# A change to a kernel

A Trainium2 kernel in raw Bass. Each change is traced through the code before it is run; then its result is given, and at the end why.

## The inputs

From the reference program:

~~~python
D_MODEL = 1024
BATCH = 1
SEQ = 256
DEPTH = 2
N_MIXERS = 2
N_RET_LAYERS = (DEPTH + N_MIXERS - 1) // N_MIXERS
N_SB_LAYERS = DEPTH // N_MIXERS
PLE_DIM = 256
D_FF = 2816
FFN_RES_WEIGHT = 0.5
RET_HEADS = 4
RET_DK = D_MODEL // RET_HEADS
RET_QK = RET_HEADS * RET_DK
RET_DV = 2 * RET_DK
RET_V = RET_HEADS * RET_DV
RET_IN = 2 * RET_QK + 2 * RET_V
RET_CHUNK = 128
ROPE_BASE = 10000.0
GN_EPS = 1e-5
SB_HEADS = 8
SB_DH = D_MODEL // SB_HEADS
SB_WIDTH = SB_HEADS * SB_DH
SB_IN = 3 * SB_WIDTH
SB_BLOCK = 128
N_NORMS = 8
RMS_EPS = 1e-6
CONV_WIDTH = D_MODEL
CONV_K = 3
N_HEADS = 16
HEAD_DIM = D_MODEL // N_HEADS
ATTN_WIDTH = N_HEADS * HEAD_DIM
MOBA_BLOCK = 256
MOBA_TOPK = 3
Q_CHUNK = 64
N_CONV_LAYERS = (DEPTH + 1) // 2
N_ATTN_LAYERS = DEPTH // 2
EPS = 1e-6
NEG = -1e30
_drawn_inputs = setup_inputs
def setup_inputs(seed=0):
    out = dict(first_inputs(seed))
    for name, value in second_inputs(seed + 1).items():
        if name != "x":
            out[name + "_2"] = value
    return out
def setup_inputs(seed=0):
    import zlib
    import numpy as np
    out = dict(_drawn_inputs(seed))
    spreads = {}
    factors = {'norm_g_2': 5.584, 'q_norm_g_2': 8.0, 'k_norm_g_2': 8.0}
    for name, (base, spread) in spreads.items():
        noise = np.random.default_rng([zlib.crc32(name.encode()), seed]).standard_normal(out[name].shape)
        drawn = base * np.exp(spread * noise) if base else spread * noise
        out[name] = __import__('jax').numpy.asarray(drawn.astype(out[name].dtype))
    for name, factor in factors.items():
        out[name] = (out[name] * factor).astype(out[name].dtype)
    return out
~~~

## The kernel

This version passes the check below. Parts that the changes do not touch are left out, as marked.

~~~python
from contextlib import ExitStack
import numpy as np
import concourse.bass as bass
from concourse import mybir
F32 = mybir.dt.float32
F32R = mybir.dt.float32r
I32 = mybir.dt.int32
ACT = mybir.ActivationFunctionType
ALU = mybir.AluOpType
AX_X = mybir.AxisListType.X
P = 128
SEQ = 256
NT = SEQ // P
D = 1024
DC = D // P
COLS = 512
SC = 2
RING = 8
RAW = 4
TURN_AHEAD = 2
BANKS = 4
F = 2816
FB = 256
FI = F // FB
FC = F // P
EPS = 1e-6
GN_EPS = 1e-5
RH, RDK, RDV = 4, 256, 512
SH, SDH = 8, 128
MH, MDH = 16, 64
TWO_PI = 2.0 * np.pi
UPAD = SEQ + 2
# ... lines 33 to 38 stand in the diff
SW_QK, SW_V, SW_QT, SW_KT, SW_HEAD = 0, 1024, 2048, 3072, 4096
SW_TRI, SW_ONES = 7168, 7296
CW_C, CW_X, CW_B, CW_Z, CW_U = 0, 1024, 2048, 3072, 4096
# ... lines 42 to 47 stand in the diff
_WIDTHS = [("ident", P), ("inv_freq", P), ("decay", RH * SEQ), ("tri", P), ("ones", P), ("dist", 384)]
# ... lines 49 to 54 left out
def constants():
# ... lines 56 to 64 left out
    for h in range(RH):
        log_gamma = np.log1p(-(2.0 ** (-5.0 - h)))
        rel = query - key
        decay.append(np.where(rel >= 0, np.exp(np.maximum(rel, 0) * log_gamma), 0.0) * RDK ** -0.5)
    put("decay", np.concatenate(decay, 1))
    put("tri", (r[:, None] >= r[None, :]))
    put("ones", 1.0)
# ... lines 72 to 88 stand in the diff
    ]
class Phase:
    def __init__(self, name, kind, n, per_block, act, dve):
        self.name, self.kind, self.n, self.per_block, self.act, self.dve = name, kind, n, per_block, act, dve
# ... lines 93 to 106 stand in the diff
                release[slot + s] = ("sums", group + 2 + (s - p.slots + 2) + 1)
            else:
                used += 1
                release[slot + s] = ("used", used)
        slot += p.slots
        group += p.groups
# ... lines 113 to 120 stand in the diff
def y_base(name):
    at = [n for n, _ in Y_WRITES].index(name)
    return sum(k for _, k in Y_WRITES[:at])
def two_pi_parts():
    parts, rest = [], TWO_PI
    for _ in range(3):
        e = 11 - int(np.floor(np.log2(abs(rest))))
        part = float(np.round(rest * 2.0 ** e) / 2.0 ** e)
# ... lines 129 to 131 left out
def reads_before(p, m, act):
# ... lines 133 to 135 left out
    order = list(PHASES.values())
    while back < 0:
        at = order.index(q)
# ... lines 139 to 147 left out
def build(nc, x, p_in, positions, norm_gains, ffn_w_gate, ffn_w_up, ffn_w_down, ret_w_in, ret_gn_gain,
          ret_w_out, sb_w_in, sb_w_out, ple_w_gate, ple_w_proj, norm_g_2, conv_w_in_2, conv_w_2,
          conv_w_out_2, attn_w_in_2, q_norm_g_2, k_norm_g_2, attn_w_out_2, consts, out):
    with ExitStack() as ctx:
        def sb(name, shape, dt=F32):
            return ctx.enter_context(nc.sbuf_tensor(name, shape, dt))
        def sem(name):
            return ctx.enter_context(nc.semaphore(name))
        raw = sb("raw", [P, RAW, SC, COLS])
        w_hi = sb("w_hi", [P, RING, SC, COLS], F32R)
        w_lo = sb("w_lo", [P, RING, SC, COLS], F32R)
        h = sb("h", [P, NT, D])
        x_both = sb("x_both", [P, DC, 2, SEQ], F32R)
        x_hi, x_lo = x_both[:, :, 0, :], x_both[:, :, 1, :]
        y_hi = sb("y_hi", [P, FC, SEQ], F32R)
        y_lo = sb("y_lo", [P, FC, SEQ], F32R)
        p_hi = sb("p_hi", [P, 2, SEQ], F32R)
        p_lo = sb("p_lo", [P, 2, SEQ], F32R)
        post_gain = sb("post_gain", [P, D])
        fg = sb("fg", [P, NT, 2, COLS])
        xg = sb("xg", [P, 2, COLS])
# ... lines 169 to 175 left out
        work = sb("work", [P, WORK])
        sums_all = ctx.enter_context(nc.psum_tensor("sums", [P, BANKS, COLS], F32))
        turn_all = ctx.enter_context(nc.psum_tensor("turn", [P, 4, COLS], F32))
        sums, turn = [sums_all[:, i, :] for i in range(BANKS)], [turn_all[:, i, :] for i in range(4)]
# ... lines 180 to 194 left out
        raw_loaded = [sem(f"raw_loaded{i}") for i in range(RAW)]
        hi_made, lo_made = sem("hi_made"), sem("lo_made")
        first_loaded, first_hi, first_lo = sem("first_loaded"), sem("first_hi"), sem("first_lo")
        slot_used, sums_done = sem("slot_used"), sem("sums_done")
# ... lines 199 to 208 left out
        xg_pair, x_hi_pair, x_lo_pair = sem("xg_pair"), sem("x_hi_pair"), sem("x_lo_pair")
        h_squared, r_in_made, r_post_made = sem("h_squared"), sem("r_in_made"), sem("r_post_made")
        pool_step = sem("pool_step")
        hid_turned = sem("hid_turned")
        r_turned, r_flat = sem("r_turned"), sem("r_flat")
        gate_added, gate_scaled, hid_made = sem("gate_added"), sem("gate_scaled"), sem("hid_made")
        y_hi_made, y_lo_made = sem("y_hi_made"), sem("y_lo_made")
# ... lines 216 to 221 stand in the diff
            "gn_step", "gate", "y", "y_step")}
        sbs = {n: sem("sb_" + n) for n in ("turned", "flat", "z", "log", "act_step", "plus", "cut", "loss_hi", "loss", "sums", "rem", "exp", "a", "o")}
        cv = {n: sem("cv_" + n) for n in ("mul", "turned", "flat", "step", "y", "pad")}
        mb = {n: sem("mb_" + n) for n in (
# ... lines 226 to 231 left out
        for name, (layer, j) in {"start": (0, 0), "down0": (0, 2), "ret_out": (0, 4), "down1": (0, 6),
                                 "ple_gate0": (1, 0), "down2": (1, 2), "sb_out": (1, 4), "down3": (1, 6)}.items():
# ... lines 234 to 236 left out
        post = {"down0": (0, 1, 0.5), "ret_out": (0, 3, 1.0), "down1": (0, 5, 0.5), "ple_gate0": (0, 7, 1.0),
                "down2": (1, 1, 0.5), "sb_out": (1, 3, 1.0), "down3": (1, 5, 0.5), "ple_gate1": (1, 7, 1.0)}
# ... lines 239 to 241 left out
        def pairs_made(b):
# ... lines 243 to 248 stand in the diff
                if kind == "used":
                    eng.wait_ge(slot_used, lin(value, 6, j))
                else:
                    eng.wait_ge(sums_done, lin(value, 4, j))
        sb_tri, sb_ones = [y_hi[:, :, :].rearrange("p c t -> p (c t)")[:, 16 * SEQ + lo:16 * SEQ + lo + P] for lo in (0, P)]
# ... lines 254 to 262 left out
        def mb_transposed(half):
            if half == 0:
                return work[:, MW_QT:MW_QT + 1024], work[:, MW_KT:MW_KT + 1024]
            rows = fg[:, :, :, :].rearrange("p t q n -> p (t q n)")
            return rows[:, 0:1024], rows[:, 1024:2048]
        def mb_values(half):
            rows = post_gain[:, :] if half else work[:, MW_V:MW_V + 1024]
            return rows.rearrange("p (t n) -> p t n", t=2)
        def mb_y_bank(half, i):
            if (half, i) == (0, 1):
                return sums[(PHASES["moba_out"].group0 + 3) % BANKS]
            return turn[0] if (half, i) == (1, 1) else turn[3]
        def mb_p_bank(hd):
            return turn[2 + hd % 2]
# ... lines 277 to 294 stand in the diff
                if k:
                    before = post_order[k - 1]
                    if before.startswith("ple"):
# ... lines 298 to 303 stand in the diff
                layer, half = f // 2, f % 2
                gate = ffn_w_gate[layer, half].rearrange("(c p) n -> p c n", p=P)
# ... lines 306 to 313 stand in the diff
                    load_x(1, 0)
                    for c, sign in enumerate((first_loaded, raw_loaded[0])):
                        sp.dma_start(raw[:, 0, c, 0:FB], gate[:, c, block]).then_inc(sign, 16)
                        sp.dma_start(raw[:, 0, c, FB:2 * FB], up[:, c, block]).then_inc(sign, 16)
# ... lines 318 to 323 left out
                else:
                    for s in range(4):
                        load_slot(ph.slot0 + s, parts(ph.slot0 + s, s, block))
                with sp.Fori(0, (FI - 1) // 2) as j:
# ... lines 328 to 340 stand in the diff
                    if b == 2 and between:
                        between()
                    for s in range(ph.per_block):
                        plain(ph.slot0 + b * ph.per_block + s, w, SC * s, col)
            def load_x(t, q):
                cols = slice(q * COLS, (q + 1) * COLS)
                sp.dma_start(h[:, t, cols], x[0, t * P:(t + 1) * P, cols]).then_inc(x_loaded[t][q], 16)
# ... lines 348 to 360 left out
            def ret_constants(hd):
# ... lines 362 to 367 left out
                sp.dma_start(work[:, RW_DECAY:RW_DECAY + SEQ], consts[:, c0:c0 + SEQ]).then_inc(decay_loaded, 16)
            for hd in range(RH):
                for s in range(4):
                    plain(ph.slot0 + 12 * hd + s, ret_w_in[0], SC * s, 2 * D + hd * RDV)
                if hd:
# ... lines 373 to 379 stand in the diff
            load_post("ret_out")
            out_weights("ret_out", ret_w_out[0], lambda: ret_constants(RH - 1))
            for layer in range(2):
                if layer:
                    ffn_weights(2)
                    sp.wait_ge(hid_turned, 3)
# ... lines 386 to 406 left out
        def _(pe):
            def products(bank, t, n, c0, hi, lo, first, last, sign, between=None):
                pe.wait_ge(lo_made, n + 1)
                rows = slice(t * P, (t + 1) * P)
                for c in range(SC):
                    a, b = hi[:, c0 + c, rows], lo[:, c0 + c, rows]
                    wh, wl = w_hi[:, n % RING, c, :], w_lo[:, n % RING, c, :]
                    pe.matmul(bank[:, :], a, wh, start=(first and c == 0), stop=False, skip_group_check=True)
                    pe.matmul(bank[:, :], a, wl, start=False, stop=False, skip_group_check=True)
                    mm = pe.matmul(bank[:, :], b, wh, start=False, stop=(last and c == SC - 1), skip_group_check=True)
                    if between and c == 0:
                        between()
                if sign is not None:
                    mm.then_inc(sign, 1)
# ... lines 421 to 506 left out
            def wait_bank(ph, m):
                pe.wait_ge(act_read, reads_before(ph, m, True))
                pe.wait_ge(dve_read, reads_before(ph, m, False))
# ... lines 510 to 533 left out
            def turn_h(b, t, parts=range(2)):
                for q in parts:
                    pe.wait_ge(h_new, 4 * (b - 1) + 2 * t + q + 1)
                    for c in range(4):
                        mm = pe.transpose(turn[2 * t + q][:, c * P:(c + 1) * P],
                                          h[:, t, (4 * q + c) * P:(4 * q + c + 1) * P], ident[:, :])
                    mm.then_inc(h_turned, 1)
# ... lines 541 to 549 left out
            def out_proj(name, b, hi, lo, waits, hooks):
                ph = PHASES[name]
                ws = ph.slots - ph.window
                opened = set()
                def part(s, t):
                    g = 2 * t + s % 2
                    if s < 2:
                        wait_bank(ph, g)
                    for key in (s, (s, t)):
                        if key in waits:
                            waits[key]()
                    last = s >= ph.slots - 2
                    sign = sums_done if last else (slot_used if t == 1 else None)
                    if b is None and (s, t) == (ph.slots - 3, 1):
                        sign = tail_part
                    if b is None and (s, t) == (ph.slots - 1, 1):
                        products_by_halves(t, ph.slot0 + s, SC * (s // 2), hi, lo)
                        return
                    products(sums[(ph.group0 + g) % BANKS], t, ph.slot0 + s, SC * (s // 2), hi, lo,
                             g not in opened, last, sign)
                    opened.add(g)
                for s in range(ws):
                    for t in range(NT):
                        part(s, t)
                        if (s, t) in hooks:
                            hooks[s, t]()
                    if s in hooks:
                        hooks[s]()
                for s in range(ws, ph.slots):
                    part(s, 0)
                for s in range(ws, ph.slots):
# ... lines 581 to 586 stand in the diff
                        mm = pe.transpose(turn[0][:, c * SEQ + t * P:c * SEQ + (t + 1) * P],
                                          work[:, HW_HID + t * FB + c * P:HW_HID + t * FB + (c + 1) * P], ident[:, :])
                mm.then_inc(hid_turned, 1)
            def pair_products(banks, n0, s0, j=None):
                pe.wait_ge(hi_made, lin(n0 + 2, RING, j))
# ... lines 592 to 598 left out
                for s in (s0, s0 + 1):
                    for fc in range(4):
                        for c in range(SC):
                            mm = pe.matmul(banks[:, fc, 0:SEQ], w_lo[:, (n0 + s - s0) % RING, c, fc * P:(fc + 1) * P],
# ... lines 603 to 608 left out
            def ffn(f, b):
# ... lines 610 to 642 left out
                def last_hidden():
                    pe.wait_ge(dve_read, ph.dve0 + 2 * FI)
                    turn_hidden()
                    if f == 0:
                        pe.wait_ge(g2_loaded, 16 * 6)
                        pe.transpose(turn[1][:, 0:42], work[0:42, GW:GW + P], ident[0:42, 0:42]).then_inc(gains_turned, 1)
                    if f % 2:
                        pe.wait_ge(p_loaded, 32 * (f // 2 + 1))
                        for c in range(2):
                            for t in range(NT):
                                mm = pe.transpose(turn[1][:, c * SEQ + t * P:c * SEQ + (t + 1) * P],
                                                  work[:, 1024 + 256 * t + c * P:1024 + 256 * t + (c + 1) * P], ident[:, :])
# ... lines 655 to 663 stand in the diff
                    pe.matmul(turn[3][:, 0:P], constant, constant, start=True, stop=True)
# ... lines 665 to 676 left out
            def ret_turn_r(b):
                pe.wait_ge(r_in_made, 2 * b + 2)
                for t in range(NT):
                    mm = pe.transpose(turn[3][:, t * P:(t + 1) * P], r_in[:, t:t + 1].to_broadcast([P, P]), ident[:, :])
# ... lines 681 to 917 left out
        def _(pool):
            pool.memset(neg_half[:, :], -0.5).then_inc(const_made, 1)
            pool.wait_ge(const_made, 1)
            step = [0]
            def rsqrt(dst, src, tmp, scale, eps, sign):
                k = src.shape[-1]
                pool.tensor_scalar(tmp, src, scale, eps, ALU.mult, ALU.add).then_inc(pool_step, 1)
                step[0] += 1
                pool.wait_ge(pool_step, step[0])
                pool.tensor_tensor(dst, tmp, neg_half[:, 0:k], ALU.pow).then_inc(sign, 1)
# ... lines 928 to 937 stand in the diff
            def norm_post(name, t):
# ... lines 939 to 988 left out
        def _(act):
            split_next = [0]
            junk_written = []
            def squared(sem, value):
                if junk_written:
# ... lines 994 to 1003 stand in the diff
                    split_next[0] += 1
            def x_part(b, t, between=None):
                def high(lo, hi):
                    rows = xg[:, lo // 4, (lo % 4) * P:(lo % 4 + hi - lo) * P].rearrange("p (c t) -> p c t", c=hi - lo)
# ... lines 1008 to 1024 left out
            def squares(name, t):
                ph = PHASES[name]
                for n in range(2):
                    act.wait_ge(sums_done, ph.group0 + 2 * t + n + 1)
# ... lines 1029 to 1040 stand in the diff
                split_to(base + ph.slots + 4)
                if b is not None:
                    x_part(b, 0)
                if read:
# ... lines 1045 to 1064 left out
            def ffn(f, b):
# ... lines 1066 to 1070 left out
                def hidden_hi():
                    act.wait_ge(hid_turned, f + 1)
                    act.activation(y_hi[:, FC - 2:FC, :], turn[0][:, :].rearrange("p (c t) -> p c t", c=2),
                                   ACT.Copy).then_inc(y_hi_made, 1)
                def block_silu(k, j):
                    act.wait_ge(gate_scaled, lin((FI - 1) * f + k + 1, 2, j))
                    act.activation(work[:, HW_GATE:HW_GATE + 512], work[:, HW_GATE:HW_GATE + 512], ACT.Silu).then_inc(act_read, 2)
# ... lines 1078 to 1084 stand in the diff
                    silu(t)
                act.wait_ge(r_turned, f + 1)
                act.activation(work[:, HW_R:HW_R + SEQ], turn[3][:, 0:SEQ], ACT.Copy).then_inc(r_flat, 1)
# ... lines 1088 to 1393 left out
        def _(dve):
            split_next = [0]
# ... lines 1396 to 1402 stand in the diff
                    split(split_next[0])
                    split_next[0] += 1
            def x_part(b, t, between=None):
                gain = pre_gain[boundaries[b]]
                def scale(lo, hi):
                    q, cols = lo // 4, slice((lo % 4) * P, (lo % 4 + hi - lo) * P)
# ... lines 1409 to 1411 left out
                def subtract(lo, hi):
                    rows = xg[:, lo // 4, (lo % 4) * P:(lo % 4 + hi - lo) * P].rearrange("p (c t) -> p c t", c=hi - lo)
# ... lines 1414 to 1447 left out
            def add_normed(name, b, t, ready):
                ready()
                dve.wait_ge(r_post_made, 2 * post_order.index(name) + t + 1)
                for q in range(2):
                    dve.scalar_tensor_tensor(out=h[:, t, q * COLS:(q + 1) * COLS], in0=fg[:, t, q, :],
                                             scalar=r_post[:, t:t + 1], in1=h[:, t, q * COLS:(q + 1) * COLS],
                                             op0=ALU.mult, op1=ALU.add).then_inc(h_new, 1)
            def out_phase(name, b, late, first, then):
                ph = PHASES[name]
                base, free = ph.slot0, ph.slot0 + ph.slots - ph.window + RING
# ... lines 1458 to 1463 stand in the diff
                split_to(base + ph.slots + 4)
                if b is not None:
# ... lines 1466 to 1471 stand in the diff
                          lambda t: add_normed(name, b, t, lambda: dve.wait_ge(dve_read, ph.dve0 + 2 * t + 2)))
# ... lines 1473 to 1491 left out
            def ffn(f, b):
# ... lines 1493 to 1501 left out
                def block_sums(k, j):
                    banks = (sums_all, turn_all)[k]
                    dve.wait_ge(sums_done, lin(ph.group0 + 2 * k + 4, 4, j))
                    for at, fc, sign, by in ((HW_GATE, 0, gate_added, 1), (HW_UP, 2, dve_read, 2)):
                        dve.tensor_reduce(work[:, at:at + 512].rearrange("p (c t) -> p c t", c=2),
                                          banks[:, fc:fc + 2, :].rearrange("p c (h t) -> p c t h", h=2), AX_X, ALU.add).then_inc(sign, by)
# ... lines 1508 to 1525 stand in the diff
                        split(n, j)
                        split(n + 1, j)
                        block_hidden(k, j)
# ... lines 1529 to 1534 stand in the diff
                    if f == 0:
# ... lines 1536 to 1543 left out
            def angles():
                dve.wait_ge(rope_loaded, 16 * 2)
                steps = [0]
                def step(ins):
# ... lines 1548 to 1645 left out
                dve.tensor_tensor(g, g, work[:, RW_GN:RW_GN + 512], ALU.mult).then_inc(mx["gate"], 1)
            def rows(hd, t):
                y = work[:, RW_Y + t * 512:RW_Y + (t + 1) * 512]
                dve.wait_ge(mx["gn_r"], 2 * hd + t + 1)
                if hd:
                    dve.wait_ge(mx["turned"], 2 * hd)
                dve.tensor_scalar(y, turn[3 - t][:, :], gn_mv[:, 2 * t:2 * t + 1], gn_r[:, t:t + 1],
                                  ALU.subtract, ALU.mult).then_inc(mx["y_step"], 1)
                counts["y"] += 1
                dve.wait_ge(mx["y_step"], counts["y"])
                dve.wait_ge(mx["gate"], 2 * hd + t + 1)
                dve.tensor_tensor(y, y, work[:, RW_G + t * 512:RW_G + (t + 1) * 512], ALU.mult).then_inc(mx["y"], 1)
# ... lines 1658 to 1769 left out
                            dve.tensor_scalar(y, u, tap, None, ALU.mult).then_inc(cv["step"], 1)
# ... lines 1771 to 1908 left out
def kernel(**inputs):
# ... lines 1910 to 1915 left out
    for name, a in named.items():
        arrays[f"in_{name}_dram"] = a
        args.append(nc.dram_tensor(f"in_{name}_dram", a.shape, mybir.dt.from_np(a.dtype), kind="ExternalInput").ap())
# ... lines 1919 to 1922 left out
~~~

## The check

Each version is built for the chip and then run in the instruction-level simulator with its race detector on. The run must end, and the outputs must be finite and agree with the reference within bounds. A version can fail by a data race, a semaphore race, a deadlock, NaN or inf, wrong values, a read of memory that it has not written, or a refusal by the build. The simulator fills memory that was never written with NaN and refuses most reads of bytes that still belong to an earlier tile.

## Change 1, to the kernel above

~~~diff
--- before.py
+++ after.py
@@ -33,6 +33,7 @@
 MAGIC = 1.5 * 2.0 ** 23
 HW_SILU, HW_HID, HW_P = 0, 512, 1024
 HW_GATE, HW_UP, HW_Y, HW_R = 5632, 6144, 6656, 8448
+HW_S, HW_X0, HW_X1, HW_RY = (5632, 0), 7680, 6656, 0
 EW_E, EW_S = 1536, 3584
 RW_QK, RW_COS, RW_QKT, RW_G = 0, 1024, 2048, 4096
 RW_P, RW_Y, RW_GN, RW_DECAY, RW_SIN, RW_R = 5120, 5504, 6528, 7040, 7296, 8320
@@ -42,6 +43,7 @@
 CW_Y = CW_U + 4 * UPAD
 MW_Q, MW_K, MW_V, MW_Z, MW_QT, MW_KT = 0, 1024, 2048, 3072, 4096, 5120
 MW_HEAD, MW_DIST, MW_SQ = 6144, 7680, 8064
+TW = 1536
 AW_FREQ, AW_ANGLE, AW_K, AW_KH, AW_POS, AW_POSF = 1536, 1792, 2048, 2304, 2816, 3072
 GW = 2688
 WORK = 8704
@@ -72,17 +74,50 @@
     own = np.where(r[None, :] <= r[:, None], r[:, None] - r[None, :], 1e32)
     put("dist", np.concatenate([own, P + r[:, None] - r[None, :], own], 1))
     return c
+PAIRS = {0: [(8, "spare")], 1: [(8, "work"), (6, "spare")], 2: [(8, "work"), (6, "spare")], 3: [(8, "work"), (6, "spare")]}
+T1, T3, T2, T4 = range(4)
+PAIR_BEFORE = [sum(len(PAIRS[g]) for g in range(f)) for f in range(4)]
+LOAD_STEPS = {f: {1: (0, 1), 2: (2, 3), 3: (4,), 4: (5,), 5: (6,), 6: (7,)} if len(PAIRS[f]) == 2 else {i: (i - 1,) for i in range(1, 5)}
+              for f in PAIRS}
+SUM_STEPS = {f: {4: (0,), 5: (1,), 6: (2,), 7: (3,), 8: (4, 5), 9: (6, 7)} if len(PAIRS[f]) == 2 else {i: (i - 6,) for i in range(6, 10)}
+             for f in PAIRS}
+def seven_order(f):
+    rows = [row for row, _ in PAIRS[f]]
+    paired = [r for row in rows for r in (row, row + 1)]
+    free = [r for r in range(FI - 1) if r not in paired]
+    def each(name):
+        return [(name, i) for i in range(len(rows))]
+    order = [(r, 1) for r in free[:6]] + each("p1") + [("p3", 0)] + each("p6")
+    order += [("p3", 1)] if len(rows) == 2 else [(free[6], 1)]
+    order += each("p7") + each("p2")
+    order += [] if len(rows) == 2 else [(free[7], 1)]
+    order += each("p5")
+    if len(rows) == 2:
+        order += [("p4", 0), (0, 0), ("p4", 1), (1, 0)]
+    else:
+        order += [(0, 0), ("p4", 0), (1, 0), (2, 0), (3, 0)]
+    return order + [(r, 0) for r in free if (r, 0) not in order] + [(FI - 1, 0), (FI - 1, 1)]
+SEVEN_ORDER = {f: seven_order(f) for f in PAIRS}
+LEFT = {"p6": T2, "p7": T3, "p5": T1, "p4": T4}
+RIGHT = {"p1": (0, 0), "p2": (1, 0), "p3": (1, 1)}
+def summed(entry):
+    return entry[0] in LEFT
+def whole(f, entry):
+    if entry[0] in RIGHT:
+        return PAIRS[f][entry[1]][0] + RIGHT[entry[0]][0], RIGHT[entry[0]][1]
+    return entry
 def phase_list():
     ffn_in = ("in", FI, 4, 1, 1)
-    down = ("out", FC, 0, 1, 1)
+    def down(f):
+        return "out", len(SEVEN_ORDER[f]), 0, 1, 1
     return [
-        ("ffn_in0", *ffn_in), ("down0", *down),
+        ("ffn_in0", *ffn_in), ("down0", *down(0)),
         ("ret_in", "in", 12, 4, 1, 0), ("ret_out", "out", 16, 0, 1, 1),
-        ("ffn_in1", *ffn_in), ("down1", *down),
+        ("ffn_in1", *ffn_in), ("down1", *down(1)),
         ("ple_proj0", "in", 2, 1, 1, 0), ("ple_gate0", "out", 8, 0, 1, 0),
-        ("ffn_in2", *ffn_in), ("down2", *down),
+        ("ffn_in2", *ffn_in), ("down2", *down(2)),
         ("sb_in", "in", 6, 4, 1, 0), ("sb_out", "out", 8, 0, 1, 1),
-        ("ffn_in3", *ffn_in), ("down3", *down),
+        ("ffn_in3", *ffn_in), ("down3", *down(3)),
         ("ple_proj1", "in", 2, 1, 1, 0), ("ple_gate1", "out", 8, 0, 1, 0),
         ("conv_in", "in", 8, 4, 1, 0), ("conv_out", "out", 8, 0, 0, 0),
         ("moba_in", "in", 8, 4, 1, 0), ("moba_out", "out", 8, 0, 0, 0),
@@ -93,14 +128,20 @@
         self.slots = n * per_block if kind == "in" else n
         self.groups = 2 * n if kind == "in" else 4
         self.act_reads = 4 * RH if name == "ret_in" else act * self.groups
+        self.f = int(name[-1]) if name.startswith("down") else None
         self.window = 0 if kind == "in" else 8 if name.startswith("ple") else 4 if n == 8 else 6
 def make_plan():
     phases, slot, group, used, act, dve = {}, 0, 0, 0, BANKS, BANKS
-    release = {}
+    release, raw_order, sums_order = {}, [], {}
     for row in phase_list():
         p = Phase(*row)
         p.slot0, p.group0, p.act0, p.dve0 = slot, group, act, dve
         for s in range(p.slots):
+            if p.f is not None and summed(SEVEN_ORDER[p.f][s]):
+                made, pair = SEVEN_ORDER[p.f][s]
+                sums_order[slot + s] = (p.f, pair, LEFT[made])
+            else:
+                raw_order.append(slot + s)
             if p.kind == "in" and s % p.per_block == p.per_block - 1:
                 release[slot + s] = ("sums", group + 2 * (s // p.per_block) + 2)
             elif p.kind == "out" and s >= p.slots - 2:
@@ -113,8 +154,9 @@
         act += p.act_reads
         dve += p.dve * p.groups
         phases[p.name] = p
-    return phases, release, slot
-PHASES, RELEASE, SLOTS = make_plan()
+    return phases, release, slot, raw_order, sums_order
+PHASES, RELEASE, SLOTS, RAW_ORDER, SUMS_ORDER = make_plan()
+RAW_AT = {n: r for r, n in enumerate(RAW_ORDER)}
 MOBA_BLOCKS = [(0, 0), (1, 0), (0, 1), (1, 1), (2, 0), (2, 1), (3, 0), (3, 1)]
 TAIL = [(0, 0, 512), (0, 512, 1024), (1, 0, 512), (1, 512, 768), (1, 768, 1024)]
 Y_WRITES = [("ffn0", FI), ("ret", 2 * RH), ("ffn1", FI), ("ffn2", FI), ("sb", SH), ("ffn3", FI), ("conv", DC), ("moba", 4)]
@@ -216,6 +258,10 @@
         p_turned, p_hi_made, p_lo_made = sem("p_turned"), sem("p_hi_made"), sem("p_lo_made")
         gated, gated_sq, fg_made = sem("gated"), sem("gated_sq"), sem("fg_made")
         trig_step, trig_made, angle_made = sem("trig_step"), sem("trig_made"), sem("angle_made")
+        t_loaded, t_step = {home: sem("t_loaded_" + home) for home in ("work", "spare")}, sem("t_step")
+        y_added = sem("y_added")
+        s_step, s_made, s_hi_made, s_lo_made = sem("s_step"), sem("s_made"), sem("s_hi_made"), sem("s_lo_made")
+        shared_read, shared_added = sem("shared_read"), sem("shared_added")
         out_sent, tail_part, tail_half = sem("out_sent"), sem("tail_part"), sem("tail_half")
         mx = {n: sem("mx_" + n) for n in (
             "r_turned", "r_flat", "trig", "qk", "roped", "rope_step", "turned", "scores", "weights", "p_high", "p_low", "v_low", "mixed", "stats", "gn_r",
@@ -243,6 +289,20 @@
             return sum(name.startswith("ple") for name in boundaries[:b + 1])
         def lin(value, step, j):
             return value if j is None else j * step + value
+        def summed_block(home, m):
+            if home == "work":
+                return work[:, TW + 1024 * m:TW + 1024 * (m + 1)].rearrange("p (c n) -> p c n", c=SC)
+            if m == T2:
+                return post_gain[:, :].rearrange("p (c n) -> p c n", c=SC)
+            return {T1: fg[:, 0], T4: fg[:, 1], T3: xg}[m][:, :, :]
+        def slot_source(n):
+            if n in SUMS_ORDER:
+                f, pair, m = SUMS_ORDER[n]
+                return summed_block(PAIRS[f][pair][1], m)
+            return raw[:, RAW_AT[n] % RAW]
+        def row_sums(pair, half):
+            at = 4 * pair + 2 * half
+            return x_both[:, at:at + 2, :, :].rearrange("p a h t -> p (a h t)")
         def wait_slot_free(eng, n, j=None):
             if n >= RING:
                 kind, value = RELEASE[n - RING]
@@ -277,18 +337,24 @@
         @block.sync
         def _(sp):
             def load_slot(n, parts, j=None):
-                if n >= RAW:
-                    sp.wait_ge(lo_made, lin(n - RAW + 1, RING, j))
+                r = RAW_AT[n]
+                if r >= RAW:
+                    sp.wait_ge(lo_made, lin(RAW_ORDER[r - RAW] + 1, RING, j))
                 for dst, src in parts:
-                    sp.dma_start(dst, src).then_inc(raw_loaded[n % RAW], 16)
+                    sp.dma_start(dst, src).then_inc(raw_loaded[r % RAW], 16)
             def plain(n, w, slot_row, col):
-                load_slot(n, [(raw[:, n % RAW, c, :], w[(slot_row + c) * P:(slot_row + c + 1) * P, col:col + COLS])
+                load_slot(n, [(raw[:, RAW_AT[n] % RAW, c, :], w[(slot_row + c) * P:(slot_row + c + 1) * P, col:col + COLS])
                               for c in range(SC)])
             def out_weights(name, w, between=None):
                 ph = PHASES[name]
                 for s in range(ph.slots):
-                    plain(ph.slot0 + s, w, (s // 2) * SC, (s % 2) * COLS)
-                    if s == 4 and between:
+                    row, col = s // 2, s % 2
+                    if ph.f is not None:
+                        if summed(SEVEN_ORDER[ph.f][s]):
+                            continue
+                        row, col = whole(ph.f, SEVEN_ORDER[ph.f][s])
+                    plain(ph.slot0 + s, w, row * SC, col * COLS)
+                    if s == (4 if ph.f is None else ph.slots - ph.window - 1) and between:
                         between()
             def load_post(name):
                 k = post_order.index(name)
@@ -298,6 +364,10 @@
                         sp.wait_ge(fg_made, 4 * (int(before[-1]) + 1))
                     else:
                         sp.wait_ge(dve_read, PHASES[before].dve0 + 4)
+                if name.startswith("down"):
+                    f = int(name[-1])
+                    pair = [home for _, home in PAIRS[f]].index("spare")
+                    sp.wait_ge(lo_made, PHASES[name].slot0 + SEVEN_ORDER[f].index(("p6", pair)) + 1)
                 layer, j, _ = post[name]
                 sp.dma_start(post_gain[:, :], norm_gains[layer, j, :].partition_broadcast(P)).then_inc(post_loaded, 16)
             def ffn_weights(f):
@@ -306,8 +376,8 @@
                 up = ffn_w_up[layer, half].rearrange("(c p) n -> p c n", p=P)
                 ph = PHASES[f"ffn_in{f}"]
                 def parts(n, s, col):
-                    return [(raw[:, n % RAW, :, 0:FB], gate[:, SC * s:SC * s + SC, col]),
-                            (raw[:, n % RAW, :, FB:2 * FB], up[:, SC * s:SC * s + SC, col])]
+                    return [(raw[:, RAW_AT[n] % RAW, :, 0:FB], gate[:, SC * s:SC * s + SC, col]),
+                            (raw[:, RAW_AT[n] % RAW, :, FB:2 * FB], up[:, SC * s:SC * s + SC, col])]
                 block = slice((FI - 1) * FB, FI * FB)
                 if f == 0:
                     load_x(0, 0)
@@ -328,13 +398,12 @@
                     for s in range(8):
                         n = ph.slot0 + 4 + s
                         load_slot(n, parts(n, s % 4, bass.ds(j * (2 * FB) + FB * (s // 4), FB)), j)
-                load_post(f"down{f}")
                 if f % 2:
                     if f == 3:
                         sp.wait_ge(p_turned, 1)
                     for t in range(NT):
                         sp.dma_start(work[:, 1024 + 256 * t:1280 + 256 * t], p_in[layer, 0, t * P:(t + 1) * P, :]).then_inc(p_loaded, 16)
-                out_weights(f"down{f}", ffn_w_down[layer, half])
+                out_weights(f"down{f}", ffn_w_down[layer, half], lambda: load_post(f"down{f}"))
             def in_weights(name, w, cols, between=None):
                 ph = PHASES[name]
                 for b, col in enumerate(cols):
@@ -373,7 +442,7 @@
                     ret_constants(hd - 1)
                 for s in range(4):
                     n = ph.slot0 + 12 * hd + 4 + s
-                    load_slot(n, [(raw[:, n % RAW, :, i * RDK:(i + 1) * RDK],
+                    load_slot(n, [(raw[:, RAW_AT[n] % RAW, :, i * RDK:(i + 1) * RDK],
                                    w[:, SC * s:SC * s + SC, i * D + hd * RDK:i * D + (hd + 1) * RDK]) for i in range(2)])
                 for s in range(4):
                     plain(ph.slot0 + 12 * hd + 8 + s, ret_w_in[0], SC * s, 4 * D + hd * RDV)
@@ -581,6 +650,67 @@
                     if s == ph.slots - TURN_AHEAD and b is not None:
                         turn_h(b, 0)
                     part(s, 1)
+            def seven_down(f, b, rows, last_hidden):
+                ph = PHASES[f"down{f}"]
+                order = SEVEN_ORDER[f]
+                yb = y_base(f"ffn{f}")
+                ws = ph.slots - ph.window
+                shared = turn[3]
+                banks = [sums[(ph.group0 + g) % BANKS] for g in range(4)]
+                def plain_part(s, t):
+                    row, n = order[s]
+                    last = s >= ph.slots - 2
+                    if (row, n) == (FI - 1, 1):
+                        pe.wait_ge(shared_added, 4 * f + 4)
+                    sign = sums_done if last else (slot_used if t == 1 else None)
+                    products(banks[2 * t + n], t, ph.slot0 + s, SC * row, y_hi, y_lo, s == 0, last, sign)
+                def rows_of(row, t):
+                    cols = slice(t * P, (t + 1) * P)
+                    return [[y[:, SC * row + c, cols] for c in range(SC)] for y in (y_hi, y_lo)]
+                def sums_of(pair, m):
+                    halves = [row_sums(pair, half).rearrange("p (m c t) -> p m c t", m=4, c=SC) for half in range(2)]
+                    return [[s_[:, m, c, :] for c in range(SC)] for s_ in halves]
+                def one_product(s):
+                    name, pair = order[s]
+                    row = PAIRS[f][pair][0]
+                    n = ph.slot0 + s
+                    if name in ("p3", "p6"):
+                        pe.wait_ge(s_lo_made, PAIR_BEFORE[f] + pair + 1)
+                    if name in ("p6", "p7", "p5"):
+                        pe.wait_ge(shared_read, 5 * f + {"p6": 1, "p7": 2, "p5": 4}[name])
+                    bank = {"p2": banks[0], "p3": banks[1], "p4": banks[2]}.get(name, shared)
+                    if name in ("p1", "p2", "p4"):
+                        highs, lows = rows_of(row if name == "p1" else row + 1, 1 if name == "p4" else 0)
+                    else:
+                        highs, lows = sums_of(pair, {"p5": 0, "p6": 1, "p7": 2, "p3": 3}[name])
+                    pe.wait_ge(lo_made, n + 1)
+                    for c in range(SC):
+                        wh, wl = w_hi[:, n % RING, c, :], w_lo[:, n % RING, c, :]
+                        pe.matmul(bank[:, :], highs[c], wh, start=((name, pair, c) == ("p1", 0, 0)), stop=False, skip_group_check=True)
+                        pe.matmul(bank[:, :], highs[c], wl, start=False, stop=False, skip_group_check=True)
+                        mm = pe.matmul(bank[:, :], lows[c], wh, start=False, stop=(bank is shared and c == SC - 1), skip_group_check=True)
+                    mm.then_inc(slot_used, 1)
+                rows(yb + FI - 2)()
+                for g in range(4):
+                    wait_bank(ph, g)
+                for s in range(ws):
+                    if isinstance(order[s][0], str):
+                        if order[s] == ("p3", 0):
+                            rows(yb + FI - 1)()
+                        one_product(s)
+                        continue
+                    for t in range(NT):
+                        plain_part(s, t)
+                    if s == 1:
+                        last_hidden()
+                for s in range(ws, ph.slots):
+                    if s == ph.slots - 2:
+                        rows(yb + FI)()
+                    plain_part(s, 0)
+                for s in range(ws, ph.slots):
+                    if s == ph.slots - TURN_AHEAD:
+                        turn_h(b, 0)
+                    plain_part(s, 1)
             def turn_hidden():
                 for c in range(2):
                     for t in range(NT):
@@ -655,9 +785,7 @@
                         mm.then_inc(p_turned, 1)
                 def rows(count):
                     return lambda: pe.wait_ge(y_lo_made, count)
-                out_proj(f"down{f}", b + 1, y_hi, y_lo,
-                         {0: rows(y_base(f"ffn{f}") + FI - 2), FC - 4: rows(y_base(f"ffn{f}") + FI - 1),
-                          FC - 2: rows(y_base(f"ffn{f}") + FI)}, {1: last_hidden})
+                seven_down(f, b + 1, rows, last_hidden)
             def warm(count):
                 constant = neg_half[:, 0:1].to_broadcast([P, P])
                 for _ in range(count):
@@ -928,10 +1056,19 @@
             def norm_in(b, t):
                 pool.wait_ge(h_squared, 2 * b + t + 1)
                 rsqrt(r_in[:, t:t + 1], h_sq[:, t:t + 1], tmp_in[:, t:t + 1], 1.0 / D, EPS, r_in_made)
+            def load_block(f, step):
+                w = ffn_w_down[f // 2, f % 2]
+                row, home = PAIRS[f][step // 4]
+                m = step % 4
+                r, n = {T1: (row, 0), T3: (row, 1), T2: (row + 1, 1), T4: (row + 1, 0)}[m]
+                src = w[r * SC * P:(r + 1) * SC * P, n * COLS:(n + 1) * COLS].rearrange("(c p) n -> p c n", p=P)
+                pool.dma_start(summed_block(home, m), src).then_inc(t_loaded[home], 16)
             def scale_gates(f):
                 for i in range(1, FI):
                     pool.wait_ge(r_flat, f + 1)
                     pool.wait_ge(gate_added, (FI - 1) * f + i)
+                    for step in LOAD_STEPS[f].get(i, ()):
+                        load_block(f, step)
                     gate = work[:, HW_GATE:HW_GATE + 512].rearrange("p (c t) -> p c t", c=2)
                     pool.tensor_tensor(gate, gate, work[:, HW_R:HW_R + SEQ].unsqueeze(1).to_broadcast([P, 2, SEQ]),
                                        ALU.mult).then_inc(gate_scaled, 1)
@@ -994,10 +1131,15 @@
                     act.wait_ge(*junk_written[-1])
                 junk_written.append((sem, value))
             def split(n, j=None):
-                act.wait_ge(raw_loaded[n % RAW], lin(32 * (n // RAW + 1), 64, j))
+                if n in SUMS_ORDER:
+                    f, pair, m = SUMS_ORDER[n]
+                    act.wait_ge(t_step, 4 * (PAIR_BEFORE[f] + pair) + m + 1)
+                else:
+                    r = RAW_AT[n]
+                    act.wait_ge(raw_loaded[r % RAW], lin(32 * (r // RAW + 1), 64, j))
                 wait_slot_free(act, n, j)
                 act.activation(w_hi[:, n % RING].rearrange("p c n -> p (c n)"),
-                               raw[:, n % RAW].rearrange("p c n -> p (c n)"), ACT.Copy).then_inc(hi_made, 1)
+                               slot_source(n).rearrange("p c n -> p (c n)"), ACT.Copy).then_inc(hi_made, 1)
             def split_to(n):
                 while split_next[0] < min(n, SLOTS):
                     split(split_next[0])
@@ -1029,12 +1171,38 @@
                     squared(act_read, ph.act0 + 2 * t + n + 1)
                     act.activation(junk[:, 0:COLS], sums[(ph.group0 + 2 * t + n) % BANKS][:, :], ACT.Square,
                                    scale=D ** -0.5 / post[name][2], accum_out=f_sq[:, 2 * t + n:2 * t + n + 1]).then_inc(act_read, 1)
+            def seven_copies(ph):
+                f, base, order = ph.f, ph.slot0, SEVEN_ORDER[ph.f]
+                pairs = len(PAIRS[f])
+                banks = [sums[(ph.group0 + g) % BANKS] for g in range(4)]
+                first, second = work[:, HW_X0:HW_X0 + 512], work[:, HW_X1:HW_X1 + 512]
+                split_to(base + RING + 2)
+                for pair in range(pairs):
+                    act.wait_ge(s_made, PAIR_BEFORE[f] + pair + 1)
+                    act.activation(row_sums(pair, 0), work[:, HW_S[pair]:HW_S[pair] + 1024], ACT.Copy).then_inc(s_hi_made, 1)
+                    split_to(base + RING + 4)
+                def after(name):
+                    s = order.index((name, pairs - 1))
+                    split_to(base + s + RING)
+                    act.wait_ge(slot_used, RELEASE[base + s][1])
+                after("p1")
+                act.activation(banks[0][:, :], turn[3][:, :], ACT.Copy).then_inc(shared_read, 1)
+                after("p6")
+                act.activation(first, turn[3][:, :], ACT.Copy).then_inc(shared_read, 1)
+                after("p7")
+                act.activation(banks[2][:, :], turn[3][:, :], ACT.Copy).then_inc(shared_read, 1)
+                act.activation(second, turn[3][:, :], ACT.Copy).then_inc(shared_read, 1)
+                after("p5")
+                act.wait_ge(shared_added, 4 * f + 1)
+                act.activation(first, turn[3][:, :], ACT.Copy).then_inc(shared_read, 1)
             def out_phase(name, b, late, read):
                 ph = PHASES[name]
                 base, free = ph.slot0, ph.slot0 + ph.slots - ph.window + RING
                 split_to(min(base + RING + 1, free))
                 for fn in late:
                     fn()
+                if ph.f is not None:
+                    seven_copies(ph)
                 split_to(free)
                 if read:
                     read(0)
@@ -1078,7 +1246,7 @@
                 def block_hi(k, j):
                     act.wait_ge(hid_made, lin((FI - 1) * f + k + 1, 2, j))
                     act.activation(y_hi[:, bass.ds(lin(2 * k, 4, j), 2), :],
-                                   work[:, HW_Y:HW_Y + 512].rearrange("p (c t) -> p c t", c=2), ACT.Copy).then_inc(y_hi_made, 1)
+                                   work[:, HW_Y + 512 * k:HW_Y + 512 * (k + 1)].rearrange("p (c t) -> p c t", c=2), ACT.Copy).then_inc(y_hi_made, 1)
                 start(ph, b)
                 for t in range(NT):
                     act.wait_ge(r_in_made, 2 * b + t + 1)
@@ -1396,7 +1564,7 @@
             def split(n, j=None):
                 dve.wait_ge(hi_made, lin(n + 1, RING, j))
                 dve.tensor_tensor(w_lo[:, n % RING].rearrange("p c n -> p (c n)"),
-                                  raw[:, n % RAW].rearrange("p c n -> p (c n)"),
+                                  slot_source(n).rearrange("p c n -> p (c n)"),
                                   w_hi[:, n % RING].rearrange("p c n -> p (c n)").bitcast(F32), ALU.subtract).then_inc(lo_made, 1)
             def split_to(n):
                 while split_next[0] < min(n, SLOTS):
@@ -1458,6 +1626,8 @@
                 split_to(min(base + RING + 1, free))
                 for fn in late:
                     fn()
+                if ph.f is not None:
+                    seven_sums(ph)
                 split_to(free)
                 first(0)
                 then(0)
@@ -1466,6 +1636,52 @@
                     x_part(b, 0)
                 first(1)
                 then(1)
+            def seven_sums(ph):
+                f, base, order = ph.f, ph.slot0, SEVEN_ORDER[ph.f]
+                pairs = len(PAIRS[f])
+                dve.wait_ge(hid_made, (FI - 1) * (f + 1))
+                dve.wait_ge(hid_turned, f + 1)
+                for pair, (row, _) in enumerate(PAIRS[f]):
+                    made = PAIR_BEFORE[f] + pair
+                    at = HW_Y
+                    if row != FI - 3:
+                        at = HW_RY
+                        rows = slice(SC * row, SC * row + 2 * SC)
+                        dve.tensor_tensor(work[:, at:at + 1024].rearrange("p (c t) -> p c t", c=2 * SC), y_hi[:, rows, :].bitcast(F32),
+                                          y_lo[:, rows, :].bitcast(F32), ALU.add).then_inc(y_added, 1)
+                        dve.wait_ge(y_added, f)
+                    a1, a2 = (work[:, at + 512 * i:at + 512 * (i + 1)].rearrange("p (c t) -> p c t", c=SC) for i in range(2))
+                    a11, a21, a12, a22 = a1[:, :, 0:P], a1[:, :, P:SEQ], a2[:, :, 0:P], a2[:, :, P:SEQ]
+                    s1, s2, s3, s4 = (work[:, HW_S[pair] + 256 * m:HW_S[pair] + 256 * (m + 1)].rearrange("p (c t) -> p c t", c=SC)
+                                      for m in range(4))
+                    dve.tensor_tensor(s1, a21, a22, ALU.add).then_inc(s_step, 1)
+                    dve.tensor_tensor(s3, a11, a21, ALU.subtract)
+                    dve.wait_ge(s_step, 2 * made + 1)
+                    dve.tensor_tensor(s2, s1, a11, ALU.subtract).then_inc(s_step, 1)
+                    dve.wait_ge(s_step, 2 * made + 2)
+                    dve.tensor_tensor(s4, a12, s2, ALU.subtract).then_inc(s_made, 1)
+                for pair in range(pairs):
+                    made = PAIR_BEFORE[f] + pair
+                    dve.wait_ge(s_hi_made, made + 1)
+                    dve.tensor_tensor(row_sums(pair, 1), work[:, HW_S[pair]:HW_S[pair] + 1024], row_sums(pair, 0).bitcast(F32),
+                                      ALU.subtract).then_inc(s_lo_made, 1)
+                    split_to(base + RING + 2)
+                banks = [sums[(ph.group0 + g) % BANKS] for g in range(4)]
+                first, second = work[:, HW_X0:HW_X0 + 512], work[:, HW_X1:HW_X1 + 512]
+                def add_shared(g, read, part, op, after=None):
+                    if after:
+                        dve.wait_ge(shared_added, 4 * f + after)
+                    dve.wait_ge(shared_read, 5 * f + read)
+                    dve.tensor_tensor(banks[g][:, :], banks[g][:, :], part, op).then_inc(shared_added, 1)
+                last = max(s for s, entry in enumerate(order[:-1]) if entry[0] == "p3" or entry[1] == 1 and entry[0] not in LEFT and entry[0] not in RIGHT)
+                split_to(base + last + RING)
+                dve.wait_ge(slot_used, RELEASE[base + last][1])
+                add_shared(1, 2, first, ALU.add)
+                split_to(base + order.index(("p7", pairs - 1)) + RING + 1)
+                add_shared(1, 4, second, ALU.subtract, 1)
+                split_to(base + order.index(("p5", pairs - 1)) + RING)
+                add_shared(3, 5, first, ALU.add)
+                add_shared(1, 5, first, ALU.add, 2)
             def plain_post(name, b, late):
                 ph = PHASES[name]
                 out_phase(name, b, late, lambda t: gain_rows(name, t),
@@ -1508,18 +1724,29 @@
                 def block_hidden(k, j):
                     dve.wait_ge(dve_read, lin(ph.dve0 + 2 * k + 4, 4, j))
                     dve.wait_ge(act_read, lin(ph.act0 + 2 * k + 4, 4, j))
-                    dve.tensor_tensor(work[:, HW_Y:HW_Y + 512], work[:, HW_UP:HW_UP + 512], work[:, HW_GATE:HW_GATE + 512],
+                    dve.tensor_tensor(work[:, HW_Y + 512 * k:HW_Y + 512 * (k + 1)], work[:, HW_UP:HW_UP + 512], work[:, HW_GATE:HW_GATE + 512],
                                       ALU.mult).then_inc(hid_made, 1)
                 def block_lo(k, j):
                     dve.wait_ge(y_hi_made, lin(y_base(f"ffn{f}") + k + 1, 2, j))
                     at = bass.ds(lin(2 * k, 4, j), 2)
-                    dve.tensor_tensor(y_lo[:, at, :], work[:, HW_Y:HW_Y + 512].rearrange("p (c t) -> p c t", c=2),
+                    dve.tensor_tensor(y_lo[:, at, :], work[:, HW_Y + 512 * k:HW_Y + 512 * (k + 1)].rearrange("p (c t) -> p c t", c=2),
                                       y_hi[:, at, :].bitcast(F32), ALU.subtract).then_inc(y_lo_made, 1)
+                def weight_sum(f, step):
+                    home = PAIRS[f][step // 4][1]
+                    before = 4 * PAIR_BEFORE[f] + step
+                    m = step % 4
+                    t1, t3, t2, t4 = (summed_block(home, i).rearrange("p c n -> p (c n)") for i in range(4))
+                    dst, a, b_ = {T1: (t1, t3, t1), T3: (t3, t2, t3), T2: (t2, t2, t1), T4: (t4, t4, t2)}[m]
+                    if m == T1:
+                        dve.wait_ge(t_loaded[home], 64 * sum(any(h == home for _, h in PAIRS[g]) for g in range(f + 1)))
+                    else:
+                        dve.wait_ge(t_step, before)
+                    dve.tensor_tensor(dst, a, b_, ALU.subtract).then_inc(t_step, 1)
                 start(ph, b)
                 hidden(0)
                 hidden(1)
                 split_to(ph.slot0 + 12)
-                with dve.Fori(0, (FI - 1) // 2) as j:
+                for j in range((FI - 1) // 2):
                     for k in range(2):
                         n = ph.slot0 + 12 + 4 * k
                         block_sums(k, j)
@@ -1529,6 +1756,8 @@
                         split(n + 2, j)
                         split(n + 3, j)
                         block_lo(k, j)
+                        for step in SUM_STEPS[f].get(2 * j + k + 1, ()):
+                            weight_sum(f, step)
                 split_next[0] = ph.slot0 + 4 * FI + 8
                 def late():
                     hidden_lo()
~~~

### Trace

1. The diff, hunk by hunk.
 - Constants: `HW_S = (5632, 0)`, `HW_X0 = 7680`, `HW_X1 = 6656`, `HW_RY = 0`, and `TW = 1536`, all offsets in `work`.
 - `PAIRS`, `seven_order`, `LEFT`, `RIGHT`: slot orders for the down phases.
 - `make_plan`: `RAW_ORDER` and `SUMS_ORDER`. Summed slots no longer occupy a raw slot.
 - New semaphores: `t_loaded`, `t_step`, `y_added`, `s_step`, `s_made`, `s_hi_made`, `s_lo_made`, `shared_read`, `shared_added`.
 - `summed_block`, `slot_source`, `row_sums`: blocks in `work`, `fg`, `xg`, `post_gain`, and sums in `x_both`.
 - Sync: raw indices through `RAW_AT`, and `load_post` moved into the down weights.
 - PE: `seven_down` replaces `out_proj`, with `turn[3]` as `shared`.
 - Pool: `load_block` in `scale_gates`.
 - ACT: `split`, `seven_copies`, and a double-buffered `HW_Y`.
 - DVE: `seven_sums`, `weight_sum`, and `Fori` replaced by `range`.

2. Do the slot counts and release values agree? For f=0 the free rows are 0..7. The order holds 6 plain, p1, p3, p6, (6,1), p7, p2, (7,1), p5, (0,0), p4, (1,0), (2,0), (3,0), four more with n=0, then (10,0), (10,1): 25 slots. For f=1 the free rows are 0..5 and the count is 28. With window 6, `ws` is 19 or 22, and everything after it is plain: four rows with n=0 and the two of row 10. Each summed or one-sided slot ends in `mm.then_inc(slot_used, 1)`, and each plain slot increments once at t=1. The final two signal `sums_done` as 1st and 2nd for t=0, then 3rd and 4th for t=1. `release` expects `group+3` and `group+4`. These agree.

3. Is raw numbering right inside loops? In `load_slot` the four slots behind `slot0+4+s` are `slot0+s`, all in one `ffn_in`, so `RAW_ORDER[r - RAW] + 1` advances by 8 per trip, as `lin(..., RING, j)` assumes. Eight slots per trip are two turns of `RAW`, hence the 64. With j as a Python integer, `lin` and `bass.ds` give plain numbers on DVE: trip 0 with k=0 names rows 0..1, and trip 4 with k=1 names 18..19. Consistent.

4. Is the algebra right? `weight_sum` makes T1 = B12−B11, T3 = B22−B12, T2 = B22−T1, and the last one B21−T2, the negated T4. Sums of rows: s1 = A21+A22, s3 = A11−A21, s2 = s1−A11, s4 = A12−s2. `shared` accumulates P1, then P6, P7, P5. Bank 0 receives P1 and then P2; bank 2 receives U3 and then the negated P4. Bank 1 receives P3 + U2 − U3 + (U3+P5), and bank 3 receives U3+P5. This is the seven-product scheme with correct signs.

5. Banks 0 and 2 get no `start=True`; ACT seeds them. The PSUM page of the Trainium skill says that ScalarE writes leave the written bits alone, and that a matmul without the first flag adds where the bit is set. The preceding input products cover the bank's 512 columns in the printed halves, which leaves bits set. Some of the starting flags of that phase are left out, so this stays resting on unseen lines, without a contradiction in the printed ones.

6. Does the `work` map overlap? The loaded weight blocks are 1536..5632. Pair 0's sums are 5632..6656, over GATE and UP. The two `HW_Y` halves are 6656..7680, and X0 is 7680..8192. X1 at 6656 overwrites the row data after `seven_sums` has read it. For pair 0 in every f, row 8 equals `FI - 3`, so `at = HW_Y` and the sums at 5632 are disjoint from it. Down0 has only that pair and is clean here.

7. Now pair 1, first present at f=1: row 6, so `at = HW_RY`, which is 0. `HW_S[1]` is also 0. The add writes y_hi + y_lo into `work[:, 0:1024]`, followed by `dve.wait_ge(y_added, f)`, which with f=1 is met by that one add. Then a1 is 0..512 and a2 is 512..1024. By columns:
 - a11 is 0..127 and 256..383.
 - a21 is 128..255 and 384..511.
 - a12 is 512..639 and 768..895.
 - a22 is 640..767 and 896..1023.
 - s1 is 0..255, s2 256..511, s3 512..767, s4 768..1023.

 The question is whether the sources survive their own outputs. `dve.tensor_tensor(s1, a21, a22, ALU.add).then_inc(s_step, 1)` writes 0..255, which holds the first chunk of a11 and of a21.

8. The next instruction is `dve.tensor_tensor(s3, a11, a21, ALU.subtract)`. It reads 0..255 with no wait in between: `dve.wait_ge(s_step, 2 * made + 1)` stands after it. Could the queue close this? The VectorE page of the Trainium skill says the drain between two ops does not make a same-engine read after a write safe. The surrounding code follows that rule: `rows` waits on `mx["y_step"]` before reading y, and s2 waits for s1 here. So s3 reads bytes that s1 writes with nothing ordering them. In pair 0 the two ops were independent, which is why no wait was placed there.

9. Even executed strictly in order, s3's first chunk would use s1 in place of a11 and a21, s2 would use a destroyed a11, and s3's write to 512..767 removes the first chunks of a12 and a22 before s4. Wrong values would follow at the output, at f=1, 2 and 3. The race at the s1/s3 pair is met first, while the values are only compared at the end.

10. Remaining places, briefly. Pair 1 reusing 0..1024 against `HW_SILU`/`HW_HID`: `dve.wait_ge(hid_turned, f + 1)` shows PE has read the hidden rows. `p_in` sits at 1024..1536, clear of it. Pool's loads into `work` start at gate 1, and the users of those bytes before that lie partly in left-out lines. `post_gain` as T2: `load_post` waits `lo_made` of the ("p6", pair) slot, issued after `ws - 1`, which lies beyond that slot. `fg` and `xg` blocks end with the splits that read them; `row_sums` in `x_both` is written only after the input products. For deadlock, PE's `shared_added` wait for 4f+4 is before (10,1), and DVE's four adds wait on slots earlier in the order. DVE splits as far as each needs beforehand.

11. Weighing: the certain fault is `HW_RY` equal to `HW_S[1]`, met in down1 on every schedule. Its first symptom is an unordered DVE write and read of `work[:, 0:256]`, which the race detector should report. If it ignored same-engine pairs, the sums would be wrong all the same. The forecast is a data race.

Verdict before the run: it fails with a data race (chance of passing: 4 in 100).

### Result

The version failed with a data race.

~~~text
RaceCondition: Single-core race (core 0)
READ(work) without proper synchronization with prior op WRITE(work) which is DVE instruction #460, but this READ is only synchronized with DVE instructions through #459.
Prior Instruction I-10910 : DVE TensorTensor wait:S[y_added]>=1 out=[dt.float32@work_set:[[8704, 128], [1, 256]]] in=[dt.float32@work_set+128:[[8704, 128], [256, 2], [1, 128]], dt.float32@work_set+640:[[8704, 128], [256, 2], [1, 128]]] op=AluOpType.add  update:S[s_step]++1
Current Instruction I-10911 : DVE TensorTensor out=[dt.float32@work_set+512:[[8704, 128], [1, 256]]] in=[dt.float32@work_set:[[8704, 128], [256, 2], [1, 128]], dt.float32@work_set+128:[[8704, 128], [256, 2], [1, 128]]] op=AluOpType.subtract 
~~~

## Trying a fix

Steps 7 and 8 found this fault: I-10910 writes `s1` to `work` columns 0 to 255, which I-10911 reads as `a11` and `a21`. `HW_RY` needs 1024 columns outside `HW_S[1]`. Columns 7680 to 8703 fit, because `HW_X0` and `HW_R` are idle then.

~~~diff
--- before.py
+++ after.py
@@ -34,5 +34,5 @@
 HW_SILU, HW_HID, HW_P = 0, 512, 1024
 HW_GATE, HW_UP, HW_Y, HW_R = 5632, 6144, 6656, 8448
-HW_S, HW_X0, HW_X1, HW_RY = (5632, 0), 7680, 6656, 0
+HW_S, HW_X0, HW_X1, HW_RY = (5632, 0), 7680, 6656, 7680
 EW_E, EW_S = 1536, 3584
 RW_QK, RW_COS, RW_QKT, RW_G = 0, 1024, 2048, 4096
~~~

Row data and sums become disjoint, and 7680 + 1024 equals `WORK`. The `hid_made` wait follows the last use of `HW_R`, and ACT writes `HW_X0` only after `s_made` for both pairs. The main risks are left-out users of columns 8192 to 8447, and a second fault in down1 to down3, such as a Pool load into `work` before earlier readers finish. The printed waits make passing more likely than not. Chance of passing: 77 in 100.

The patched version passed the check.

The pass bears out the forecast: with `HW_RY` at 7680 the race is gone, and the outputs of the whole program agree with the reference within bounds. The patch cures the fault, adds no wait and gives up nothing of the change; the printed lines show no other place to mend. The reason given for the new range names only `HW_X0` and `HW_R`, but columns 8192 to 8447 belong to neither. That they were free rested on left-out lines, as the forecast said. The patched version was not run on a chip.

## Why change 1 failed

The rule that decides the case is from the VectorE page of the Trainium skill: the drain between two DVE ops does not make a read after a write safe. Before the change these row sums did not exist, so there was nothing to protect.

A chip would be harmed too. Whatever the timing of the unordered read, s3's write at 512..767 destroys the first chunk of a12 before s4 reads it.

The trace in hindsight. The forecast was right. Steps 7 and 8 decided it; pair 0 escaped because its rows are at 6656 and its sums at 5632. Step 9's in-order damage follows from the column ranges (not run).

Step 5 is unsupported in "cover the bank's 512 columns in the printed halves": the printed matmul writes only `banks[:, fc, 0:SEQ]`, 256 columns, and any product that writes the other half is in left-out lines. The step did say it rested on unseen lines. Step 10 also leaned on left-out lines, for earlier users of the `work` bytes.

The patched version keeps ACT's seeding of banks 0 and 2 and the waits of step 10, so its pass closes those doubts for the simulator only. The trace named no second fault, and the run showed none.

To carry over. When scratch offsets are chosen per case, as with `HW_S[pair]` and `HW_RY`, work out the ranges of outputs and sources for every case. A pair of DVE ops left without a wait because they are independent in one case can become a read after a write in another.
